# A change to a kernel

A Trainium2 kernel in raw Bass. Each change is traced through the code before it is run; then its result is given, and at the end why.

## The inputs

From the reference program:

~~~python
D_MODEL = 1024
BATCH = 1
SEQ = 512
DEPTH = 1
DEC_BATCH = 1
DEC_SEQ = 64
PAST_LEN = 1024
CHUNK = 64
D_MIX = D_MODEL
D_POOL = D_MIX // 2
POOL_WINDOWS = (2, 4, 8, 16)
N_POOL_GROUPS = len(POOL_WINDOWS)
POOL_GROUP_W = D_POOL // N_POOL_GROUPS
POOL_HIST = max(POOL_WINDOWS) - 1
D_FOX = D_MIX - D_POOL
FOX_HEADS = 8
FOX_HEAD_DIM = D_FOX // FOX_HEADS
Q_BLOCK = 128
N_MEM = 256
MEM_HEADS = 4
MEM_HEAD_DIM = D_MODEL // MEM_HEADS
D_FF = ((8 * D_MODEL // 3 + 127) // 128) * 128
CONV_W = 3
D_IN = D_POOL + 3 * D_FOX + FOX_HEADS
FORGET_BIAS = 3.0
EPS = 1e-6
kernel_name = 'hybrid_pool_fox_stream_encoder_step'
_drawn_inputs = setup_inputs
def setup_inputs(seed: int = 0) -> dict:
    key = jax.random.key(seed)
    ks = jax.random.split(key, 32)
    f32 = jnp.float32
    nrm = lambda k, shape, s: jax.random.normal(k, shape, f32) * s
    inp = {
        'x_prompt': nrm(ks[0], (BATCH, SEQ, D_MODEL), 1.0),
        'x_sample': nrm(ks[1], (DEC_BATCH, DEC_SEQ, D_MODEL), 1.0),
        'cache_fox_k': nrm(ks[2], (DEPTH, DEC_BATCH, PAST_LEN, FOX_HEADS, FOX_HEAD_DIM), 1.0),
        'cache_fox_v': nrm(ks[3], (DEPTH, DEC_BATCH, PAST_LEN, FOX_HEADS, FOX_HEAD_DIM), 1.0),
        'cache_fox_logf': jax.nn.log_sigmoid(FORGET_BIAS + nrm(ks[4], (DEPTH, DEC_BATCH, PAST_LEN, FOX_HEADS), 1.0)),
        'state_pool': nrm(ks[5], (DEPTH, DEC_BATCH, POOL_HIST, D_POOL), 1.0),
        'state_ffn_conv': nrm(ks[6], (DEPTH, DEC_BATCH, CONV_W - 1, D_FF), 1.0),
        'cache_mem_k': nrm(ks[7], (DEPTH, DEC_BATCH, N_MEM, MEM_HEADS, MEM_HEAD_DIM), 1.0),
        'cache_mem_v': nrm(ks[8], (DEPTH, DEC_BATCH, N_MEM, MEM_HEADS, MEM_HEAD_DIM), 1.0),
        'mem_prompt': nrm(ks[9], (BATCH, N_MEM, D_MODEL), 1.0),
        'g_mix': 1.0 + nrm(ks[10], (DEPTH, D_MODEL), 0.05),
        'w_in': nrm(ks[11], (DEPTH, D_MODEL, D_IN), D_MODEL ** -0.5),
        'b_f': FORGET_BIAS + nrm(ks[12], (DEPTH, FOX_HEADS), 0.5),
        'w_pool': nrm(ks[13], (DEPTH, N_POOL_GROUPS, POOL_GROUP_W, POOL_GROUP_W), POOL_GROUP_W ** -0.5),
        'pool_scale': 1.0 + nrm(ks[14], (DEPTH, D_POOL), 0.1),
        'w_o': nrm(ks[15], (DEPTH, D_MIX, D_MODEL), D_MIX ** -0.5),
        'g_xq': 1.0 + nrm(ks[16], (DEPTH, D_MODEL), 0.05),
        'g_mkv': 1.0 + nrm(ks[17], (DEPTH, D_MODEL), 0.05),
        'w_mq': nrm(ks[18], (DEPTH, D_MODEL, D_MODEL), D_MODEL ** -0.5),
        'w_mk': nrm(ks[19], (DEPTH, D_MODEL, D_MODEL), D_MODEL ** -0.5),
        'w_mv': nrm(ks[20], (DEPTH, D_MODEL, D_MODEL), D_MODEL ** -0.5),
        'w_mo': nrm(ks[21], (DEPTH, D_MODEL, D_MODEL), D_MODEL ** -0.5),
        'g_ffn': 1.0 + nrm(ks[22], (DEPTH, D_MODEL), 0.05),
        'w_up': nrm(ks[23], (DEPTH, D_MODEL, 2 * D_FF), D_MODEL ** -0.5),
        'conv_w': nrm(ks[24], (DEPTH, CONV_W, D_FF), CONV_W ** -0.5),
        'conv_b': nrm(ks[25], (DEPTH, D_FF), 0.01),
        'w_down': nrm(ks[26], (DEPTH, D_FF, D_MODEL), D_FF ** -0.5),
        'g_final': 1.0 + nrm(ks[27], (D_MODEL,), 0.05),
    }
    return inp
def setup_inputs(seed=0):
    import zlib
    import numpy as np
    out = dict(_drawn_inputs(seed))
    spreads = {}
    factors = {'cache_fox_logf': 3.535, 'g_xq': 8.0, 'conv_b': 8.0}
    for name, (base, spread) in spreads.items():
        noise = np.random.default_rng([zlib.crc32(name.encode()), seed]).standard_normal(out[name].shape)
        drawn = base * np.exp(spread * noise) if base else spread * noise
        out[name] = __import__('jax').numpy.asarray(drawn.astype(out[name].dtype))
    for name, factor in factors.items():
        out[name] = (out[name] * factor).astype(out[name].dtype)
    return out
~~~

## The kernel

This version passes the check below. Parts that the changes do not touch are left out, as marked.

~~~python
from contextlib import ExitStack
import concourse.bass as bass
from concourse import mybir
from concourse.alu_op_type import AluOpType as ALU
ACT = mybir.ActivationFunctionType
F32 = mybir.dt.float32
F32R = mybir.dt.float32r
X = mybir.AxisListType.X
P = 128
EPS = 1e-6
MASKED = -1e30
DMA_SCRATCH = 3072
# ... lines 13 to 26 left out
def build(nc, a, o):
    TP, D = a["x_prompt"].shape[1:]
    TS = a["x_sample"].shape[1]
    T = TP + TS
    H = T // 2
    KT = D // P
# ... lines 33 to 39 left out
    MEM, MH, MD = a["cache_mem_k"].shape[2:]
    MT = MEM // P
# ... lines 42 to 49 left out
    assert sum(c[1] for c in CHUNKS) == NF
    W_V, W_QK, W_U, W_O, W_MK, W_MQ, W_MV, W_MO = 0, 4, 12, 16, 24, 32, 40, 48
    A_QK, A_U, A_POOL, A_O, A_MQ, A_MO = 0, 8, 12, 16, 24, 32
    W_UP, W_DOWN, A_UP, A_DOWN = [], [], [], []
    w_all, a_all = 56, 40
    for _, nf in CHUNKS:
# ... lines 56 to 76 left out
    with ctx:
# ... lines 78 to 80 left out
        at = {}
        here = [0]
        def place(name, shape, dtype=F32):
            size = 4
            for s in shape[1:]:
                size *= s
            at[name] = here[0]
            here[0] += (size + 31) // 32 * 32
            assert here[0] <= slab_bytes, (name, here[0], slab_bytes)
            return nc.alloc_sbuf_tensor_at(name, shape, dtype, offset=slab_at + at[name])
# ... lines 91 to 94 left out
        a_hi, a_lo = (x[:, 0:KT * T].rearrange("p (k t) -> p k t", k=KT) for x in flat_a)
        flat_b = [place(f"b_{s}", [P, KT * T + P - TS], F32R) for s in ("hi", "lo")]
        b_hi, b_lo = (x[:, 0:KT * T].rearrange("p (k t) -> p k t", k=KT) for x in flat_b)
        ident = place("ident", [P, P])
# ... lines 99 to 143 left out
        here[0] = at["decay_p"]
# ... lines 145 to 155 left out
        here[0] = at["prob_p"]
        v_out = place("v_out", [P, NT + 1, DFOX])
        z = place("z", [HEADS, T])
        z_abs = place("z_abs", [HEADS, T])
        z_min = place("z_min", [HEADS, T])
# ... lines 161 to 164 left out
        assert here[0] <= at["wf_raw"]
        here[0] = phase
        x_t = place("x_t", [P, KT, T])
        mem_at = here[0]
        mem_hi = place("mem_hi", [P, KT, MEM], F32R)
        mem_lo = place("mem_lo", [P, KT, MEM], F32R)
        here[0] = mem_at
        diff_hi = place("diff_hi", [P, 2, T], F32R)
        diff_lo = place("diff_lo", [P, 2, T], F32R)
        here[0] = at["mem_lo"] + 4 * KT * MEM
        gate_tok = place("gate_tok", [P, NT + 1, HEADS])
        assert here[0] <= at["k_new"]
        here[0] = at["decay_p"]
        sum_a = place("sum_a", [P, U_S + TS])
        sum_b = place("sum_b", [P, U_S + TS])
        diff = place("diff", [P, 2, T])
        pool_tok = place("pool_tok", [NHIST, 2, DPOOL])
        assert here[0] <= at["pt_hi"]
        here[0] = at["decay_p"]
        mem_squares = place("mem_squares", [P, MT, D])
        assert here[0] <= at["pool_tok"]
        here[0] = at["pt_hi"]
# ... lines 187 to 190 left out
        assert here[0] <= at["prob_s"]
        here[0] = at["prob_s"]
        x_again = place("x_again", [P, NT + 1, D])
        assert here[0] <= at["u_all"]
        here[0] = slab_bytes - 3 * 4 * T - 96
        gained = place("gained", [P, T])
# ... lines 197 to 202 stand in the diff
        mp = place("mp", [P, 2, 4, MEM])
        mpt_hi = place("mpt_hi", [P, MT, TP], F32R)
        mpt_lo = place("mpt_lo", [P, MT, TP], F32R)
        here[0] = mem_at + 2 * 4 * KT * MEM
        kv_tok = place("kv_tok", [P, MT, D])
        mk_hi = place("mk_hi", [P, 2, KT, MEM], F32R)
        mk_lo = place("mk_lo", [P, 2, KT, MEM], F32R)
        mv_hi = place("mv_hi", [P, 2, MT, D], F32R)
        mv_lo = place("mv_lo", [P, 2, MT, D], F32R)
        assert here[0] <= tail, (here[0], tail)
        here[0] = mem_at
# ... lines 214 to 216 left out
        up_b = place("up_b", [P, T])
# ... lines 218 to 220 left out
        hidden = place("hidden", [P, T])
# ... lines 222 to 226 left out
        ps = [ctx.enter_context(nc.psum_tensor(f"ps{n}", [P, 2, 512], F32)) for n in range(4)]
        ACC, SC, OB = ps[0:2], ps[2], ps[3]
# ... lines 229 to 270 left out
        kv_out, kv_free, kv_hi = sem("kv_out"), sem("kv_free"), sem("kv_hi")
        kv_lo, cached_lo = sem("kv_lo"), sem("cached_lo")
# ... lines 273 to 275 left out
        ms_done, ms_max, ms_exp, ms_prob = sem("ms_done"), sem("ms_max"), sem("ms_exp"), sem("ms_prob")
        mt_done, mt_hi, mt_ready = sem("mt_done"), sem("mt_hi"), sem("mt_ready")
        mo_done, mo_hi, mo_ready = sem("mo_done"), sem("mo_hi"), sem("mo_ready")
# ... lines 279 to 287 left out
        block = ctx.enter_context(nc.Block())
        def halves(acc):
            return acc[:, :, 0:H]
        def by_half(x):
            return x.rearrange("p (h t) -> p h t", h=2)
        def three(mm, out, w, x, first, last):
# ... lines 294 to 302 stand in the diff
                    for h in range(2):
                        mm = nc.tensor.matmul(acc[:, h, 0:H], w[slot][:, c], x[:, k, h * H:h * H + H],
                                              start=(k == 0 and w is w_hi and x is x_hi),
                                              stop=(k == total - 1 and w is w_lo))
            if feature_tiles[-1] == total - 1:
                mm.then_inc(weight_used, 1)
        def round_weights(eng, n, slot):
            eng.wait_ge(weight_landed[slot], (n // 2) * 16 + 16 if isinstance(n, int) else n * 8 + (16 - 8 * slot))
            if not isinstance(n, int) or n >= 2:
                eng.wait_ge(weight_used, n - 1)
            nc.scalar.activation(w_hi[slot][:], w_raw[slot][:], ACT.Copy).then_inc(weight_hi_ready, 1)
        def rest_of_weights(eng, n, slot):
            eng.wait_ge(weight_hi_ready, n + 1)
            nc.vector.tensor_tensor(w_lo[slot][:], w_raw[slot][:], w_hi[slot][:].bitcast(F32),
                                    ALU.subtract).then_inc(weight_lo_ready, 1)
        def minus(out, x, hi):
            return nc.vector.tensor_tensor(out, x, hi, ALU.subtract)
        def scaled_minus(out, x, scale, hi):
            return nc.vector.scalar_tensor_tensor(out, x, scale, hi, ALU.mult, ALU.subtract)
        def f32(x):
            return x.bitcast(F32)
# ... lines 324 to 368 left out
        U_ORDER = [3, 2, 1, 0]
# ... lines 370 to 381 left out
        def output_pieces(n):
            j, m = divmod(n, OUTPUTS)
            bank = OB[:, m % 2]
            k = GROUPS + j
            if m < 2:
                r = slice(m * DH, m * DH + DH)
                return [(lambda x, r=r: x[r, k, 0:TP], bank[r, :])]
            return [(lambda x, h=h: x[h * DH:h * DH + DH, k, TP:T],
                     bank[h * DH:h * DH + DH, h * DH:h * DH + TS]) for h in range(2)]
        def window(engine, g, after):
            src, end = u_all[:, g, :], U_S + TS
            for k in range(g + 1):
                dst, lo = (sum_a, sum_b)[k % 2], 2 ** (k + 1) - 1
                ins = engine.tensor_tensor(dst[:, lo:end], src[:, lo:end], src[:, lo - 2 ** k:end - 2 ** k], ALU.add)
# ... lines 396 to 403 left out
        def take_turns(eng, copy, w, which):
            for n in which:
# ... lines 406 to 410 left out
                if kind == "k":
                    r = P if m < NT else TS
                    ins = copy(k_tok[0:r, m, :], bank[0:r, :])
                elif kind == "u":
                    ins = copy(pool_tok[:, m, :], bank[0:NHIST, :])
                elif kind == "f":
                    for t in range(NT + 1):
                        r = P if t < NT else TS
                        ins = copy(gate_tok[0:r, t, :], bank[0:r, t * HEADS:t * HEADS + HEADS])
                elif kind == "x":
                    ins = copy(x_t[:, m, 0:TP], bank)
# ... lines 422 to 435 stand in the diff
        def _(sp):
            sp.dma_start(rows_in[0:KT, 0, :], a["g_mix"][0].rearrange("(k p) -> k p", p=P)).then_inc(g_mix_landed, 16)
            for t in (NT, 0, 1, 2, 3):
                x = a["x_prompt"][0, t * P:t * P + P, :] if t < NT else a["x_sample"][0]
                sp.dma_start(x_tok[0:x.shape[0], t, :], x).then_inc(x_landed[t], 16)
            sp.dma_start(rows_in[0:3 * NF, 1, :], a["conv_w"][0].rearrange("j (f p) -> (j f) p", p=P)).then_inc(more_rows_landed, 16)
# ... lines 442 to 444 left out
            def load(n, slot, source, shape=None):
                if not isinstance(n, int) or n >= 2:
                    sp.wait_ge(weight_lo_ready, n - 1)
                dst = w_raw[slot][:]
                if shape is not None:
                    dst = dst[:, 0:shape[0] * shape[1]].rearrange("p (k c) -> p k c", k=shape[0])
                sp.dma_start(dst, source).then_inc(weight_landed[slot], 16)
            v_cols = slice(DPOOL + 2 * DFOX, DPOOL + 3 * DFOX)
# ... lines 453 to 469 left out
            def by_columns(n0, w, k=KT, off=(0, P), step=2 * P, rounds=KT // 2):
                source = w.rearrange(cols_k, p=P)
                with sp.Fori(0, rounds) as i:
                    for c in range(2):
                        load(i * 2 + (n0 + c), c, source[:, :, bass.ds(i * step + off[c], P)], (k, P))
            def by_rows(n0, w, r0, rounds):
                with sp.Fori(0, rounds) as i:
# ... lines 477 to 494 left out
        def _(pool):
# ... lines 496 to 513 left out
            for x in flat_a + flat_b:
                nc.gpsimd.memset(f32(x[:, KT * T:]), 0.0).then_inc(consts_ready, 1)
# ... lines 516 to 581 left out
            pool.wait_ge(kv_out, 2)
# ... lines 583 to 586 left out
            pool.wait_ge(kv_out, 4)
            pool.dma_start(o["mem_v_prompt"][0, 0].rearrange("(t p) h d -> p t (h d)", p=P), kv_tok[:]).then_inc(stored, 16)
            pool.wait_ge(stored, 16 * 10)
            pool.wait_ge(kv_lo, 1)
            pool.dma_start(kv_tok[:], a["cache_mem_v"][0, 0].rearrange("(t p) h d -> p t (h d)", p=P)).then_inc(cv_landed, 16)
            for t in range(MT):
                pool.wait_ge(kv_hi, 2 + t)
                nc.gpsimd.tensor_tensor(mv_lo[:, 1, t, :], kv_tok[:, t, :], f32(mv_hi[:, 1, t, :]),
                                        ALU.subtract).then_inc(cached_lo, 1)
# ... lines 596 to 601 left out
        def _(act):
# ... lines 603 to 606 left out
            def copy(out, x, scale=1.0):
                return nc.scalar.activation(out, x, ACT.Copy, scale=scale)
# ... lines 609 to 619 left out
            copy(a_hi[:, :, TP:T], x_gained_s[:]).then_inc(hs_hi_ready, 1)
            round_weights(act, 0, 0)
            for k in range(KT):
# ... lines 623 to 625 left out
                copy(a_hi[:, k, 0:TP], (SC[:, 1], OB[:, 0])[k % 2], g_mix[:, k:k + 1]).then_inc(h_hi_ready, 1)
# ... lines 627 to 630 left out
            copy(wf_hi[:, :, 0:HEADS], wf_raw[:]).then_inc(wf_hi_ready, 1)
# ... lines 632 to 634 left out
            for t in (NT, 0, 1, 2, 3):
# ... lines 636 to 638 left out
                copy(v_out[0:r, t, :], bank).then_inc(v_copied, 1)
# ... lines 640 to 643 left out
            def finish_q(j):
                n, b, acc = W_QK + 2 * j, j % 2, ACC[0]
# ... lines 646 to 654 left out
            def finish_k(j):
                n, b, acc = W_QK + 2 * j + 1, j % 2, ACC[j == 0]
                act.wait_ge(weight_used, n + 1)
                copy(by_half(k_hi[:, b, :]), halves(acc))
                copy(by_half(k_new[:, j, :]), halves(acc)).then_inc(qk_hi_ready, 1)
# ... lines 660 to 663 left out
            for s in range(STEPS):
# ... lines 665 to 668 left out
                if e == 6 and j < PAIRS:
# ... lines 670 to 672 left out
                    copy(vc_hi[:], vc_raw[:]).then_inc(vc_hi_ready, 1)
# ... lines 674 to 686 left out
                for t in turns_of(s):
                    what = TURNS[t]
                    act.wait_ge(turn_done, t + 1)
                    if what[0] == "K":
                        if what[1] >= 1:
                            act.wait_ge(scores_done, ENTRIES * what[1])
                        copy(kc_hi[:, what[2] * 512:what[2] * 512 + 512], TB[t % 2]).then_inc(turn_hi_ready, 1)
                    else:
# ... lines 695 to 698 left out
                        copy(pt_hi[0:rows, t % 2, 0:width], TB[t % 2][0:rows, 0:width]).then_inc(turn_hi_ready, 1)
# ... lines 700 to 710 left out
            def pool_operand(n):
# ... lines 712 to 714 left out
                copy(diff_hi[:, n % 2, :], diff[:, n % 2, :]).then_inc(diff_hi_ready, 1)
            def pool_result(n):
                g = U_ORDER[n]
                act.wait_ge(pool_done, n + 1)
                copy(by_half(b_hi[:, g, :]), halves(ACC[n % 2]), pool_scale[:, g:g + 1]).then_inc(pool_hi_ready, 1)
# ... lines 720 to 723 left out
            copy(wp_hi[:], wp_raw[:]).then_inc(wp_hi_ready, 1)
# ... lines 725 to 740 left out
            for q in range(4):
                n = len(MISCS) - 4 + q
                act.wait_ge(misc_turned, n + 1)
                for c in range(2):
                    k = 2 * q + c
                    ins = copy(mem_hi[:, k, :], MISC[n % 4][:, c * MEM:c * MEM + MEM], g_mkv[:, k:k + 1])
                ins.then_inc(misc_taken[0], 1)
            def residual_steps(w0, first, sums):
                with act.Fori(0, KT // 2) as i:
                    for c in range(2):
                        k = i * 2 + c
                        round_weights(act, k + (w0 + 2), c)
                        act.wait_ge(gained_ready, k + (first + 1))
                        copy((a_hi if first == 0 else b_hi)[:, bass.ds(k, 1), :].rearrange("p k t -> p (k t)"),
                             gained[:]).then_inc(act_hi_ready, 1)
                        act.wait_ge(sum_ready, k + sums)
                        nc.scalar.activation(squares[:], x_t[:, bass.ds(k, 1), :].rearrange("p k t -> p (k t)"),
# ... lines 758 to 768 left out
            root(1, ACC[1])
            act.wait_ge(mem_stat_dve, 1)
            act.wait_ge(stored, 16 * 8)
            for t in range(MT):
                copy(kv_tok[:, t, :].rearrange("p (b c) -> p b c", b=2), (SC, OB)[t][:], stat[:, 20 + t:21 + t]).then_inc(kv_out, 1)
            with act.Fori(0, KT // 2) as i:
                for c in range(2):
                    k = i * 2 + c
                    round_weights(act, k + (W_MQ + 2), c)
                    act.wait_ge(acc_free, k + (A_MQ + 1))
                    copy(b_hi[:, bass.ds(k, 1), :].rearrange("p k t -> p (k t)"), gained[:], MSCALE).then_inc(mq_hi, 1)
            def memory_keys(s):
                for q in range(4):
# ... lines 782 to 788 stand in the diff
                                               bias=stat[0:r, 28 + q:29 + q], accum_out=stat[0:r, 32 + q:33 + q])
                ins.then_inc(ms_exp, 1)
            for k in range(KT):
                round_weights(act, W_MV + 2 + k, k % 2)
                if k in (0, 3):
                    memory_keys(k // 3)
                if k == 5:
                    exponentials_of(0)
            act.wait_ge(weight_used, W_MV + KT)
            for t in range(MT):
                bank = (SC, OB)[t]
                copy(kv_tok[:, t, :].rearrange("p (b c) -> p b c", b=2), bank[:], stat[:, 20 + t:21 + t]).then_inc(kv_out, 1)
            act.wait_ge(kv_out, 4)
            copy(mv_hi[:, 0], kv_tok[:]).then_inc(kv_hi, 1)
# ... lines 803 to 819 stand in the diff
            root(2, SC)
            nc.scalar.activation(stat[:, 60:61], stat[:, 61:62], ACT.Silu)
            for k, (f0, nf) in enumerate(CHUNKS):
                with act.Fori(0, nf) as i:
                    round_weights(act, i * 2 + (W_UP[k] + 2), 0)
                    act.wait_ge(gate_ready, i + (f0 + 1))
# ... lines 826 to 831 left out
                    copy(a_hi[:, bass.ds(i, 1), :].rearrange("p k t -> p (k t)"), hidden[:]).then_inc(hidden_hi, 1)
# ... lines 833 to 837 left out
            copy(conv_tok[:], MISC[0][0:4 * NF, 0:P]).then_inc(conv_tok_ready, 1)
# ... lines 839 to 847 left out
        def _(dve):
# ... lines 849 to 853 left out
            bank = OB[:, 1]
# ... lines 855 to 869 left out
            minus(a_lo[:, :, TP:T], x_gained_s[:], f32(a_hi[:, :, TP:T])).then_inc(hs_lo_ready, 1)
            rest_of_weights(dve, 0, 0)
            for k in range(KT):
# ... lines 873 to 875 left out
                scaled_minus(a_lo[:, k, 0:TP], (SC[:, 1], OB[:, 0])[k % 2], g_mix[:, k:k + 1],
                             f32(a_hi[:, k, 0:TP])).then_inc(h_lo_ready, 1)
# ... lines 878 to 880 left out
            minus(wf_lo[:, :, 0:HEADS], wf_raw[:], f32(wf_hi[:, :, 0:HEADS])).then_inc(wf_ready, 1)
            dve.wait_ge(consts_ready, 10)
            nc.vector.tensor_copy(ident_r[:], ident[:]).then_inc(masks_split, 1)
# ... lines 884 to 897 left out
            for n, t in enumerate((NT, 0, 1, 2, 3)):
                bank = (ACC[t // 2][:, t % 2] if t < NT else SC[0:TS, 0])
                lo, hi = (v_lo[:, t, :], v_hi[:, t, :]) if t < NT else (own_lo[:], own_hi[:])
                dve.wait_ge(v_copied, n + 1)
                minus(lo, bank, f32(hi)).then_inc(v_free, 1)
            dve.wait_ge(gate_done, 1)
            nc.vector.tensor_scalar(by_half(z[:]), OB[0:HEADS, :, 0:H], b_f[:], None, add).then_inc(gate_dve, 1)
# ... lines 905 to 910 left out
            nc.vector.tensor_copy(log_s[:, 0:PAST].rearrange("h (b t) -> h b t", b=2), SC[0:HEADS]).then_inc(gate_dve, 1)
            nc.vector.tensor_copy(log_s[:, PAST:KEYS], logf[:, TP:T]).then_inc(gate_dve, 1)
# ... lines 913 to 915 left out
            def finish_q(j):
                b, acc = j % 2, ACC[0]
# ... lines 918 to 924 left out
            def finish_k(j):
                b, acc = j % 2, ACC[j == 0]
                dve.wait_ge(qk_hi_ready, 2 * j + 2)
                minus(by_half(k_lo[:, b, :]), halves(acc), by_half(f32(k_hi[:, b, :]))).then_inc(acc_free, 1)
            def finish_u(n, slot):
                g, acc = U_ORDER[n], ACC[slot]
# ... lines 931 to 933 left out
                nc.vector.tensor_copy(u_all[:, g, U_S:U_S + TS], acc[:, 1, TP - H:H]).then_inc(acc_free, 1)
# ... lines 935 to 938 left out
            for s in range(STEPS):
# ... lines 940 to 971 left out
                if e == 7 and j < PAIRS:
                    dve.wait_ge(vc_hi_ready, j + 1)
                    minus(vc_lo[:], vc_raw[:], f32(vc_hi[:])).then_inc(vc_ready, 1)
# ... lines 975 to 980 left out
                for t in turns_of(s):
                    what = TURNS[t]
                    dve.wait_ge(turn_hi_ready, t + 1)
                    if what[0] == "K":
                        c = slice(what[2] * 512, what[2] * 512 + 512)
                        minus(kc_lo[:, c], TB[t % 2], f32(kc_hi[:, c])).then_inc(turn_ready, 1)
# ... lines 987 to 998 left out
            def mix(n):
                g = U_ORDER[n]
                w = 2 ** (g + 1)
                total, u, d = (sum_a, sum_b)[g % 2], u_all[:, g, :], diff[:, n % 2, :]
# ... lines 1003 to 1016 left out
            def mixed_low(n):
                dve.wait_ge(diff_hi_ready, n + 1)
                minus(diff_lo[:, n % 2, :], diff[:, n % 2, :], f32(diff_hi[:, n % 2, :])).then_inc(diff_lo_ready, 1)
# ... lines 1020 to 1029 left out
            minus(wp_lo[:], wp_raw[:], f32(wp_hi[:])).then_inc(wp_ready, 1)
# ... lines 1031 to 1057 left out
            def residual_steps(w0, first, gain, lo, hi):
                nc.vector.memset(square_sum[:], 0.0).then_inc(sum_ready, 1)
                with dve.Fori(0, KT // 2) as i:
                    for c in range(2):
                        k = i * 2 + c
                        rest_of_weights(dve, k + (w0 + 2), c)
                        dve.wait_ge(weight_used, k + (w0 + 1))
                        x = flat(x_t, k)
                        nc.vector.tensor_tensor(by_half(x), by_half(x), halves(ACC[c]), add).then_inc(acc_free, 1)
                        dve.wait_ge(acc_free, k + ((A_O if first == 0 else A_MO) + 1))
                        nc.vector.tensor_tensor(gained[:], x, gain[:, bass.ds(k, 1)].to_broadcast([P, T]),
                                                mult).then_inc(gained_ready, 1)
                        dve.wait_ge(act_hi_ready, k + (first + 1))
                        minus(flat(lo, k), gained[:], f32(flat(hi, k)))
                        dve.wait_ge(squared, k + (first + 1))
                        nc.vector.tensor_tensor(square_sum[:], square_sum[:], squares[:], add).then_inc(sum_ready, 1)
# ... lines 1074 to 1078 left out
            residual_steps(W_O, 0, g_xq, a_lo, a_hi)
# ... lines 1080 to 1086 left out
            with dve.Fori(0, KT // 2) as i:
                for c in range(2):
# ... lines 1089 to 1092 left out
                    nc.vector.tensor_tensor(by_half(gained[:]), halves(ACC[c]), by_half(inv_rms[:]), mult).then_inc(acc_free, 1)
                    dve.wait_ge(mq_hi, k + 1)
                    scaled_minus(flat(b_lo, k), gained[:], MSCALE, f32(flat(b_hi, k))).then_inc(mq_ready, 1)
            def memory_keys(s):
                for q in range(4):
                    dve.wait_ge(mk_hi_done, 4 * s + q + 1)
                    k = slice(2 * q, 2 * q + 2)
# ... lines 1100 to 1111 stand in the diff
                    ins = nc.vector.tensor_scalar(mp[0:r, s % 2, q, :], mp[0:r, s % 2, q, :],
                                                  stat[0:r, 36 + q:37 + q], None, mult)
                ins.then_inc(ms_prob, 1)
            for k in range(KT):
                rest_of_weights(dve, W_MV + 2 + k, k % 2)
                if k in (0, 3):
                    memory_keys(k // 3)
                if k == 5:
                    maxima(0)
                    normalise(0)
            dve.wait_ge(kv_hi, 1)
            minus(mv_lo[:, 0], kv_tok[:], f32(mv_hi[:, 0])).then_inc(kv_lo, 1)
# ... lines 1124 to 1140 stand in the diff
            root(2)
            dve.wait_ge(rms_ready, 2)
            for k, (f0, nf) in enumerate(CHUNKS):
                with dve.Fori(0, nf) as i:
                    f = i + f0
                    fc = bass.ds(f, 1)
                    rest_of_weights(dve, i * 2 + (W_UP[k] + 2), 0)
                    dve.wait_ge(weight_used, i * 2 + (W_UP[k] + 1))
                    acc = ACC[0]
                    nc.vector.tensor_tensor(gate[:, 2:2 + H], acc[:, 0, 0:H], inv_rms[:, 0:H], mult)
                    nc.vector.tensor_tensor(gate[:, 2 + H:2 + TP], acc[:, 1, 0:TP - H], inv_rms[:, H:TP], mult)
                    nc.vector.tensor_tensor(gate[:, GAP + 2:TE], acc[:, 1, TP - H:H], inv_rms[:, TP:T], mult).then_inc(acc_free, 1)
# ... lines 1153 to 1166 left out
                    nc.vector.tensor_tensor(by_half(up_b[:]), halves(ACC[1]), by_half(inv_rms[:]), mult).then_inc(acc_free, 1)
# ... lines 1168 to 1170 left out
                    nc.vector.tensor_tensor(hidden[:, TP:T], silu[:, GAP:GAP + TS], up_b[:, TP:T], mult).then_inc(hidden_ready, 1)
                    dve.wait_ge(hidden_hi, f + 1)
                    minus(flat(a_lo, i), hidden[:], f32(flat(a_hi, i))).then_inc(hidden_free, 1)
                    rest_of_weights(dve, i * 2 + (W_UP[k] + 3), 1)
                def down(k_, n, c):
                    dve.wait_ge(weight_used, n + 1)
                    x = flat(x_t, k_)
                    nc.vector.tensor_tensor(by_half(x), by_half(x), halves(ACC[c]), add).then_inc(acc_free, 1)
# ... lines 1179 to 1195 left out
        def _(pe):
            mm, turn = nc.tensor.matmul, nc.tensor.transpose
# ... lines 1198 to 1200 left out
            turn(bank[:, 0:KT], rows_in[0:KT, 0, :], ident[0:KT, 0:KT]).then_inc(cols_turned, 1)
# ... lines 1202 to 1260 left out
            for s in range(STEPS):
# ... lines 1262 to 1318 left out
                if 0 <= g < N_ENTRIES:
# ... lines 1320 to 1333 left out
                    for c in range(n_k):
                        at_c = n_0 + c
                        for vx, px in ((0, pt_hi), (0, pt_lo), (1, pt_hi)):
                            if eg < 2 * NT:
                                v, pp = (v_hi, v_lo)[vx][:, c, feats], px[:, t % 2, c * P:c * P + P]
                            elif eg < ENTRIES - 1:
                                v, pp = (vc_hi, vc_lo)[vx][:, at_c, :], px[:, t % 2, c * P:c * P + P]
                            else:
                                v, pp = (own_hi, own_lo)[vx][:, feats], px[0:TS, t % 2, 0:P]
# ... lines 1343 to 1360 left out
            def misc_turn(n):
# ... lines 1362 to 1366 left out
                if kind == "k":
                    r = P if m < NT else TS
                    for j in range(PAIRS):
                        ins = turn(bank[0:r, j * P:j * P + P], k_new[:, j, m * P:m * P + r], ident[:])
                elif kind == "u":
                    end = (NHIST + TP, U_S + TS)[m]
                    for g in range(GROUPS):
                        ins = turn(bank[0:NHIST, g * P:g * P + P], u_all[:, g, end - NHIST:end], ident[:])
                elif kind == "f":
                    for t in range(NT + 1):
                        r = P if t < NT else TS
                        ins = turn(bank[0:r, t * HEADS:t * HEADS + HEADS], logf[:, t * P:t * P + r], ident[0:HEADS, 0:HEADS])
                elif kind == "x":
                    pe.wait_ge(misc_landed, 16 * (NT + 1))
                    for t in range(NT):
                        ins = turn(bank[:, t * P:t * P + P], x_again[:, t, m * P:m * P + P], ident[:])
                elif kind == "xs":
                    for k in range(KT):
                        ins = turn(bank[:, k * TS:k * TS + TS], x_again[0:TS, NT, k * P:k * P + P], ident[0:TS, 0:TS])
                else:
                    pe.wait_ge(mem_landed, 16)
                    for c in range(2):
                        for t in range(MT):
                            ins = turn(bank[:, c * MEM + t * P:c * MEM + t * P + P],
                                       mem_tok[:, t, (2 * m + c) * P:(2 * m + c) * P + P], ident[:])
# ... lines 1392 to 1398 left out
            pool_map(2)
            pool_map(3)
            for n in MIDDLE:
                misc_turn(n)
            def mean(n, value, bank):
                pe.wait_ge(sum_ready, value)
# ... lines 1405 to 1418 stand in the diff
                project(c, b_hi, b_lo, ACC[c], range(KT), KT)
                if c == 0:
                    for n in LATE:
                        misc_turn(n)
            project_all(W_O + 2, A_O + 2, b_hi, b_lo, rounds=KT // 2 - 1)
            def memory_tile(n, slot, k, first, last):
                pe.wait_ge(weight_lo_ready, n + 1)
                for t in range(MT):
                    for h in range(2):
                        for x, w in ((mem_hi, w_hi), (mem_lo, w_hi), (mem_hi, w_lo)):
                            ins = mm((SC, OB)[t][:, h], x[:, k, t * P:t * P + P], w[slot][:, h * 512:h * 512 + 512],
                                     start=(first and x is mem_hi and w is w_hi), stop=(last and w is w_lo))
# ... lines 1431 to 1435 left out
            mean(1, KT + 1, ACC[1])
            for k in range(KT // 2, KT):
                memory_tile(W_MK + k, k % 2, k, False, k == KT - 1)
            project_all(W_MQ, A_MQ, a_hi, a_lo, second=(root_done, 1))
            def memory_keys(s):
                pe.wait_ge(acc_free, A_MQ + KT)
                if s == 0:
                    pe.wait_ge(kv_out, 2)
# ... lines 1444 to 1446 left out
                for q in range(4):
                    for c in range(2):
                        for t in range(MT):
                            ins = turn(ACC[q // 2][:, q % 2, c * MEM + t * P:c * MEM + t * P + P],
                                       kv_tok[:, t, (2 * q + c) * P:(2 * q + c) * P + P], ident[:])
                    ins.then_inc(mk_turned, 1)
            def scores(s):
# ... lines 1454 to 1463 stand in the diff
            for k in range(KT):
                memory_tile(W_MV + k, k % 2, k, k == 0, k == KT - 1)
                if k in (0, 3):
                    memory_keys(k // 3)
                if k == 5:
# ... lines 1469 to 1515 stand in the diff
                for f in range(KT):
                    if c == 0:
                        pe.wait_ge(sum_ready, KT + 2 + f + 1)
                    project(c, b_hi, b_lo, ACC[c], [f], KT)
                if c == 0:
                    mean(2, 2 * KT + 2, SC)
            for k, (f0, nf) in enumerate(CHUNKS):
                project_all(W_UP[k] + 2 * (k == 0), A_UP[k] + 2 * (k == 0), b_hi, b_lo, rounds=nf - (k == 0))
                pe.wait_ge(hidden_free, f0 + nf)
                project_all(W_DOWN[k], A_DOWN[k], a_hi, a_lo, total=nf, ready=(hidden_free, f0 + nf + 1))
            turn(MISC[0][0:4 * NF, 0:P], a_last[:].rearrange("p s f -> p (s f)"), ident[:]).then_inc(conv_turned, 1)
            pe.wait_ge(acc_free, a_all)
            for t in range(NT + 1):
# ... lines 1529 to 1533 left out
                for k in range(KT):
                    ins = turn(final_bank(t)[0:r, k // 4, k % 4 * P:k % 4 * P + P], x_t[:, k, t * P:t * P + r], ident[:])
# ... lines 1536 to 1539 left out
def declare(nc, shapes):
    a = {n: nc.dram_tensor(f"in_{n}", shapes[n], F32, kind="ExternalInput").ap() for n in _INS}
    depth, batch, past, heads, dh = shapes['cache_fox_k']
    _, tp, d = shapes['x_prompt']
# ... lines 1544 to 1565 left out
~~~

## The check

Each version is built for the chip and then run in the instruction-level simulator with its race detector on. The run must end, and the outputs must be finite and agree with the reference within bounds. A version can fail by a data race, a semaphore race, a deadlock, NaN or inf, wrong values, a read of memory that it has not written, or a refusal by the build. The simulator fills memory that was never written with NaN and refuses most reads of bytes that still belong to an earlier tile.

## Change 1, to the kernel above

~~~diff
--- before.py
+++ after.py
@@ -197,6 +197,12 @@
         squares = place("squares", [P, T])
         square_sum = place("square_sum", [P, T])
         tail = at["gained"]
+        here[0] = at["gained"]
+        spt_hi = place("spt_hi", [P, MT, MH * TS], F32R)
+        assert here[0] <= at["squares"]
+        here[0] = at["squares"]
+        spt_lo = place("spt_lo", [P, MT, MH * TS], F32R)
+        assert here[0] <= at["square_sum"]
         here[0] = at["a_hi"]
         mem_tok = place("mem_tok", [P, MT, D])
         here[0] = mem_at
@@ -294,9 +300,9 @@
             mm(out, w[0], x[0], start=first, stop=False)
             mm(out, w[0], x[1], start=False, stop=False)
             return mm(out, w[1], x[0], start=False, stop=last)
-        def project(slot, x_hi, x_lo, acc, feature_tiles, total, ready=None):
+        def project(slot, x_hi, x_lo, acc, feature_tiles, total, ready=None, late=1):
             for k in feature_tiles:
-                if ready is not None and k == total - 1:
+                if ready is not None and k == total - late:
                     nc.tensor.wait_ge(*ready)
                 c = slice(k * P, k * P + P)
                 for w, x in ((w_hi, x_hi), (w_hi, x_lo), (w_lo, x_hi)):
@@ -422,14 +428,20 @@
                 else:
                     ins = copy(x_t[:, :, TP:T], bank.rearrange("p (k t) -> p k t", k=KT))
                 ins.then_inc(misc_taken[w], 1)
+        SAMPLE = MH - 1
+        def head_of(s):
+            return min(s, MH - 1)
         def memory_scores(s):
-            return (ACC[1], SC)[s % 2]
+            return (ACC[1], SC, ACC[0])[2 * s % 3]
         def memory_bank(m):
-            if m < MH:
-                return ACC[0][:]
-            return ACC[0][:, 0].rearrange("p (k t) -> p k t", k=KT)
+            return (ACC[1], SC, ACC[0])[(2 * m + 2) % 3]
+        def memory_result(m):
+            bank = memory_bank(m)
+            return bank[:, 0].rearrange("p (k t) -> p k t", k=KT) if m == SAMPLE else bank[:]
         def memory_output(x, m):
-            return x[:, 2 * m:2 * m + 2, 0:TP] if m < MH else x[:, :, TP:T]
+            return x[:, :, TP:T] if m == SAMPLE else x[:, 2 * head_of(m):2 * head_of(m) + 2, 0:TP]
+        def turned_probs(m):
+            return (spt_hi, spt_lo, MH * TS) if m == SAMPLE else (mpt_hi, mpt_lo, TP)
         def final_bank(t):
             return ps[(t + 1) % 4]
         @block.sync
@@ -782,7 +794,7 @@
                     act.wait_ge(mk_turned, 4 * s + q + 1)
                     copy(mk_hi[:, s, 2 * q:2 * q + 2, :], ACC[q // 2][:, q % 2].rearrange("p (k m) -> p k m", k=2)).then_inc(mk_hi_done, 1)
             def exponentials_of(s):
-                r = P if s < MH else TS
+                r = TS if s == SAMPLE else P
                 act.wait_ge(ms_max, s + 1)
                 for q in range(4):
                     ins = nc.scalar.activation(mp[0:r, s % 2, q, :], memory_scores(s)[0:r, q // 2, q % 2 * MEM:q % 2 * MEM + MEM], ACT.Exp,
@@ -803,17 +815,17 @@
             for s in range(MH + 1 + 2):
                 if 1 <= s <= MH:
                     exponentials_of(s)
+                if 1 <= s <= MH + 1:
+                    m = s - 1
+                    hi, _, w = turned_probs(m)
+                    act.wait_ge(mt_done, m + 1)
+                    copy(hi[:], OB[:, :, 0:w]).then_inc(mt_hi, 1)
                 if s >= 2:
                     m = s - 2
                     act.wait_ge(mo_done, m + 1)
-                    copy(memory_output(a_hi, m), memory_bank(m)).then_inc(mo_hi, 1)
-                if 1 <= s <= MH + 1:
-                    m = s - 1
-                    w = TP if m < MH else MH * TS
-                    act.wait_ge(mt_done, m + 1)
-                    copy(mpt_hi[:, :, 0:w], OB[:, :, 0:w]).then_inc(mt_hi, 1)
-                if s in (3, 4):
-                    t = s - 3
+                    copy(memory_output(a_hi, m), memory_result(m)).then_inc(mo_hi, 1)
+                if s in (2, 3):
+                    t = s - 2
                     act.wait_ge(cv_landed, 16)
                     copy(mv_hi[:, 1, t, :], kv_tok[:, t, :]).then_inc(kv_hi, 1)
             residual_steps(W_MO, KT, KT + 2)
@@ -1100,12 +1112,12 @@
                     minus(mk_lo[:, s, k, :], ACC[q // 2][:, q % 2].rearrange("p (k m) -> p k m", k=2),
                           f32(mk_hi[:, s, k, :])).then_inc(mk_ready, 1)
             def maxima(s):
-                r = P if s < MH else TS
+                r = TS if s == SAMPLE else P
                 dve.wait_ge(ms_done, s + 1)
                 after(nc.vector.tensor_reduce(stat[0:r, 24:28], memory_scores(s)[0:r].rearrange("p b (q m) -> p (b q) m", q=2), X, ALU.max))
                 nc.vector.tensor_scalar(stat[0:r, 28:32], stat[0:r, 24:28], -1.0, None, mult).then_inc(ms_max, 1)
             def normalise(s):
-                r = P if s < MH else TS
+                r = TS if s == SAMPLE else P
                 dve.wait_ge(ms_exp, s + 1)
                 after(nc.vector.reciprocal(stat[0:r, 36:40], stat[0:r, 32:36]))
                 for q in range(4):
@@ -1124,17 +1136,17 @@
             for s in range(MH + 1 + 2):
                 if 1 <= s <= MH:
                     maxima(s)
+                if 1 <= s <= MH + 1:
+                    m = s - 1
+                    hi, lo, w = turned_probs(m)
+                    dve.wait_ge(mt_hi, m + 1)
+                    minus(lo[:], OB[:, :, 0:w], f32(hi[:])).then_inc(mt_ready, 1)
+                if 1 <= s <= MH:
+                    normalise(s)
                 if s >= 2:
                     m = s - 2
                     dve.wait_ge(mo_hi, m + 1)
-                    minus(memory_output(a_lo, m), memory_bank(m), f32(memory_output(a_hi, m))).then_inc(mo_ready, 1)
-                if 1 <= s <= MH + 1:
-                    m = s - 1
-                    w = TP if m < MH else MH * TS
-                    dve.wait_ge(mt_hi, m + 1)
-                    minus(mpt_lo[:, :, 0:w], OB[:, :, 0:w], f32(mpt_hi[:, :, 0:w])).then_inc(mt_ready, 1)
-                if 1 <= s <= MH:
-                    normalise(s)
+                    minus(memory_output(a_lo, m), memory_result(m), f32(memory_output(a_hi, m))).then_inc(mo_ready, 1)
             residual_steps(W_MO, KT, g_ffn, b_lo, b_hi)
             nc.vector.memset(gate[:, 0:2], 0.0)
             nc.vector.memset(hidden[:], 0.0).then_inc(hidden_free, 1)
@@ -1405,14 +1417,14 @@
                 for h in range(2):
                     ins = mm(bank[:, h, 0:H], mean_w[:], square_sum[:, h * H:h * H + H], start=True, stop=True)
                 ins.then_inc(mean_done, 1)
-            def project_all(w0, a0, x_hi, x_lo, total=KT, rounds=KT // 2, ready=None, second=None):
+            def project_all(w0, a0, x_hi, x_lo, total=KT, rounds=KT // 2, ready=None, late=1, second=None):
                 with pe.Fori(0, rounds) as i:
                     for c in range(2):
                         pe.wait_ge(weight_lo_ready, i * 2 + (w0 + c + 1))
                         pe.wait_ge(acc_free, i * 2 + (a0 + c - 1))
                         if c == 1 and second is not None:
                             pe.wait_ge(*second)
-                        project(c, x_hi, x_lo, ACC[c], range(total), total, ready)
+                        project(c, x_hi, x_lo, ACC[c], range(total), total, ready, late)
             pe.wait_ge(acc_free, A_O)
             for c in range(2):
                 pe.wait_ge(weight_lo_ready, W_O + c + 1)
@@ -1454,10 +1466,10 @@
                 for q in range(4):
                     out = memory_scores(s)[:, q // 2, q % 2 * MEM:q % 2 * MEM + MEM]
                     for f in range(2):
-                        k = 2 * (s if s < MH else q) + f
-                        col = k * T + (q * P if s < MH else TP)
+                        k = 2 * (q if s == SAMPLE else head_of(s)) + f
+                        col = k * T + (TP if s == SAMPLE else q * P)
                         for x, kk in ((0, mk_hi), (0, mk_lo), (1, mk_hi)):
-                            ins = mm(out, flat_b[x][:, col:col + P], kk[:, s // MH, k, :],
+                            ins = mm(out, flat_b[x][:, col:col + P], kk[:, int(s == SAMPLE), k, :],
                                      start=(f == 0 and x == 0 and kk is mk_hi), stop=(f == 1 and x == 1))
                 ins.then_inc(ms_done, 1)
             pe.wait_ge(kv_out, 2)
@@ -1469,47 +1481,53 @@
                     pe.wait_ge(mq_ready, KT)
                     pe.wait_ge(mk_ready, 8)
                     scores(0)
-            for s in range(MH + 1 + 2):
-                if 1 <= s <= MH:
-                    if s >= 2:
-                        pe.wait_ge(ms_exp, s - 1)
-                    if s == 1:
-                        pe.wait_ge(kv_out, 4)
-                    scores(s)
-                if s >= 2:
-                    m = s - 2
-                    pe.wait_ge(mt_ready, m + 1)
-                    if m < MH:
-                        pe.wait_ge(kv_lo, 1)
+            def memory_turn(m):
+                pe.wait_ge(ms_prob, m + 1)
+                if m >= 1:
+                    pe.wait_ge(mt_ready, m)
+                w, r = (TS, TS) if m == SAMPLE else (P, P)
+                for b in range(MT):
+                    for q in range(4):
+                        ins = turn(OB[:, b, q * w:q * w + w], mp[0:r, m % 2, q, b * P:b * P + P], ident[0:r, 0:r])
+                ins.then_inc(mt_done, 1)
+            def memory_values(m):
+                pe.wait_ge(mt_ready, m + 1)
+                if m == SAMPLE:
+                    pe.wait_ge(cached_lo, MT)
+                else:
+                    pe.wait_ge(kv_lo, 1)
+                if m < MH:
+                    pe.wait_ge(ms_exp, m + 2)
+                else:
+                    pe.wait_ge(mo_ready, m - 2)
+                hi, lo, _ = turned_probs(m)
+                for f in range(2 * MH if m == SAMPLE else 2):
+                    if m == SAMPLE:
+                        out, k = memory_bank(m)[:, 0, f * TS:f * TS + TS], f
+                        c = slice(f // 2 * TS, f // 2 * TS + TS)
                     else:
-                        pe.wait_ge(cached_lo, MT)
-                    if m >= 1:
-                        pe.wait_ge(mo_ready, m)
-                    for f in range(2 if m < MH else 2 * MH):
-                        if m < MH:
-                            out, c, k = ACC[0][:, f], slice(0, TP), 2 * m + f
-                        else:
-                            out, k = ACC[0][:, 0, f * TS:f * TS + TS], f
-                            c = slice(f // 2 * TS, f // 2 * TS + TS)
-                        for b in range(MT):
-                            for v, pp in ((mv_hi, mpt_hi), (mv_hi, mpt_lo), (mv_lo, mpt_hi)):
-                                ins = mm(out, v[:, m // MH, b, k * P:k * P + P], pp[:, b, c],
-                                         start=(b == 0 and v is mv_hi and pp is mpt_hi), stop=(b == MT - 1 and v is mv_lo))
-                    ins.then_inc(mo_done, 1)
-                if 1 <= s <= MH + 1:
-                    m = s - 1
-                    pe.wait_ge(ms_prob, m + 1)
-                    if m >= 1:
-                        pe.wait_ge(mt_ready, m)
+                        out, c, k = memory_bank(m)[:, f], slice(0, TP), 2 * head_of(m) + f
                     for b in range(MT):
-                        for q in range(4):
-                            if m < MH:
-                                ins = turn(OB[:, b, q * P:q * P + P], mp[:, m % 2, q, b * P:b * P + P], ident[:])
-                            else:
-                                ins = turn(OB[:, b, q * TS:q * TS + TS], mp[0:TS, m % 2, q, b * P:b * P + P], ident[0:TS, 0:TS])
-                    ins.then_inc(mt_done, 1)
-            pe.wait_ge(mo_ready, MH + 1)
-            project_all(W_MO, A_MO, a_hi, a_lo)
+                        for v, pp in ((mv_hi, hi), (mv_hi, lo), (mv_lo, hi)):
+                            ins = mm(out, v[:, int(m == SAMPLE), b, k * P:k * P + P], pp[:, b, c],
+                                     start=(b == 0 and v is mv_hi and pp is hi), stop=(b == MT - 1 and v is mv_lo))
+                ins.then_inc(mo_done, 1)
+            scores(1)
+            pe.wait_ge(kv_out, 4)
+            memory_turn(0)
+            for s in range(2, MH + 1):
+                if s == 3:
+                    pe.wait_ge(ms_exp, 1)
+                elif s >= 4:
+                    pe.wait_ge(mo_ready, s - 3)
+                scores(s)
+                memory_values(s - 2)
+                memory_turn(s - 1)
+            memory_turn(MH)
+            memory_values(SAMPLE)
+            memory_values(MH)
+            pe.wait_ge(mo_ready, MH)
+            project_all(W_MO, A_MO, a_hi, a_lo, ready=(mo_ready, MH + 1), late=2)
             for c in range(2):
                 pe.wait_ge(weight_lo_ready, W_UP[0] + c + 1)
                 pe.wait_ge(acc_free, A_UP[0] + c - 1)
~~~

### Trace

1. Hunks in order.
- 197: places `spt_hi` over `gained` and `spt_lo` over `squares`.
- 294: `project` gets `late`; the `ready` wait sits at `k == total - late`.
- 422: sample becomes item 3 and prompt head 3 becomes item 4. Scores and results rotate over ACC[1], SC, ACC[0], and turned probabilities get their own tiles for the sample.
- 782, 803: ACT row counts; the `mt_hi` copy goes before `mo_hi`; `mv_hi[:, 1]` copies move to trips 2 and 3.
- 1100, 1124: the same for DVE, with `normalise` before the result subtraction.
- 1405: `project_all` passes `late` on.
- 1454: `scores` indices by SAMPLE.
- 1469: PE order rewritten as `memory_turn`, `memory_values`, `scores`; touches `ms_exp`, `ms_prob`, `mt_ready`, `mo_ready`, `kv_out`, `kv_lo`, `cached_lo`.

2. Space. T = 576, so `gained` and `squares` are 2304 bytes each, a multiple of 32. `spt_hi` is 2·256·4 = 2048 bytes, so both asserts hold. `here[0]` is then reset by `here[0] = at["a_hi"]`, and `tail` was taken earlier.

3. Banks, by `2 * s % 3`. Scores: 0→ACC[1], 1→ACC[0], 2→SC, 3→ACC[1], 4→ACC[0]. Results, by `(2 * m + 2) % 3`: 0→ACC[0], 1→SC, 2→ACC[1], 3→ACC[0], 4→SC. Turns always use OB.

4. Is each bank free when PE writes it?
- `scores(1)` to ACC[0]: its last user is `memory_keys`. `pe.wait_ge(mk_ready, 8)` came before `scores(0)`, and DVE's subtraction follows ACT's copy. Free.
- `memory_turn(0)` to OB follows `pe.wait_ge(kv_out, 4)`, the last read of the V sums. `scores(2)` to SC follows it too.
- `memory_values(0)` to ACC[0] waits `ms_exp` 2, so exp(1) has read its scores, and maxima(1) preceded exp(1).
- `scores(3)` to ACC[1] waits `ms_exp` 1.
- `memory_values(1)` to SC waits `ms_exp` 3.
- `scores(4)` to ACC[0] waits `mo_ready` 1, the result of item 0.
- `memory_values(2)` to ACC[1] waits `ms_exp` 4.
- `memory_values(3)` to ACC[0] waits `ms_exp` 5.
- `memory_values(4)` to SC waits `mo_ready` 2, the result of item 1.
- OB: `memory_turn(m)` waits `mt_ready` m.
The Trainium skill's PSUM page says two engines in one bank and quadrant at once collide. The readers here are ordered: for results and turned probabilities ACT copies, increments, then DVE subtracts; for scores DVE takes the maxima, increments `ms_max`, then ACT takes the exponentials. No overlap remains.

5. Is `mp` overwritten under a reader? exp(s) writes `mp[s % 2]`, last read by `memory_turn(s-2)`. ACT's trip s-1 waits `mt_done` s-1, which is the count of turn(s-2): exp(2) has seen 1, exp(3) has seen 2, exp(4) has seen 3. `mp[:, 1]` lies over `mem_hi` tiles 4 to 7, but exp(1) needs `scores(1)`, issued after every V tile, and the tensor-engine page states that matmuls complete in program order. Closed.

6. Is `mpt_hi` overwritten while `memory_values` still reads it? turn(1), turn(2) and turn(3) follow values(0), values(1) and values(2) on PE. turn(4) is issued before values(3), which would be fatal with one shared tile; however values(3) reads `spt_hi`/`spt_lo`, and item 4 writes `mpt`, last read by values(2). The separate tiles close it.

7. Are the bytes of `gained` and `squares` dead at item 3? The last use of `gained` is DVE's `scaled_minus(flat(b_lo, k), gained[:], ...)`, before any `ms_prob`. ACT's write of `spt_hi` waits `mt_done` 4, behind `ms_prob` 4. `squares` was last read by DVE in the first residual; DVE writes `spt_lo` after `mt_hi` 4, behind `mt_done` 4 and `ms_prob` 4. Afterwards, DVE rewrites `gained` only after `mo_hi` 5, and ACT rewrites `squares` after `mo_done` 5, both later than values(3). Both tiles are fully written, 2×256 columns, before values(3) waits `mt_ready` 4.

8. Deadlock, by hand.
- PE: scores(1); turn(0) on `ms_prob` 1 from the V loop. DVE trip 1: maxima(1), then `mt_hi` 1, then normalise(1), giving `ms_prob` 2. ACT trip 1: exp(1), copy.
- PE: scores(2), values(0) (`mt_ready` 1, `ms_exp` 2), turn(1) (`ms_prob` 2). ACT trip 2: exp(2) on `ms_max` 3, copy on `mt_done` 2, result on `mo_done` 1. DVE: maxima(2), `mt_ready` 2, normalise(2), `mo_ready` 1.
- PE trip 3: scores(3), values(1) (`ms_exp` 3), turn(2) (`ms_prob` 3). DVE reaches `mo_hi` 2 after ACT's `mo_done` 2.
- PE trip 4: scores(4) on `mo_ready` 1, values(2) on `ms_exp` 4, turn(3) on `ms_prob` 4. DVE trip 4 gives `mt_ready` 4 and `ms_prob` 5.
- turn(4), then values(3) on `mt_ready` 4 and `ms_exp` 5. Trip 5 gives `mt_ready` 5 and `mo_ready` 4. values(4) follows; trip 6 gives `mo_ready` 5.
Every wait is fed by work already issuable.

9. The earlier `cv_landed` wait: ACT blocks in trip 2 until Pool loads `cache_mem_v`. Pool needs `kv_out` 4, `stored` 160 and `kv_lo` 1. ACT makes `kv_out` 4 before the loop, and DVE makes `kv_lo` before its loop. The two printed memory stores come after `kv_out` 2 and 4. Some Pool lines are left out; nothing printed ties them to ACT trips 2 or 3. `kv_hi` 2 and 3 come in the order Pool expects, and `cached_lo` 2 precedes values(3).

10. `stat` columns: maxima(s) follows normalise(s-1) on DVE, and normalise waits `ms_exp` s. exp(s) writes 32:36 after `ms_max` s+1, behind the reciprocal of s-1. The reciprocal stays wrapped in `after`. Sample rows are 0:64 in maxima, exp, normalise and turn alike.

11. Indices. Scores for s = 3: k = 2q+f, col = k·576+512, key slot 1; for k = 7 the 128 columns run into the zeroed tail of `flat_b`. For s = 4, `head_of` is 3, so k = 6, 7 with key slot 0. Results: m = 3 uses ACC[0][:, 0] as 8×64 into `x[:, :, TP:T]`; m = 4 goes to tiles 6:8. Value slot is 1 only for m = 3. Successive `start` groups in one bank are each complete before the next begins, so clearing bits harms no sum.

12. Final projection. `mo_ready` 4 covers the results in ACC[0] (item 3) and ACC[1] (item 2). Tiles 0 to 5 need prompt heads 0 to 2 and the sample columns of item 3, all in by 4. Tiles 6 and 7 need item 4: `late=2` puts the wait for 5 at k = 6. Down projections keep `late=1`. W_MO's first two weights are rounded by the V loop, slots W_MV+8 and W_MV+9.

13. Operands: F32R tiles written by ACT copy and DVE subtract, used as moving operands; transposes use `ident[0:r, 0:r]` with r = 128 or 64. Nothing illegal appears.

14. Weighing: no fault was found. The riskiest access is turn(4) ahead of values(3), closed by `turned_probs` giving the sample its own tiles; next is values(4) into SC, closed by `pe.wait_ge(mo_ready, m - 2)`. The remaining doubt is in left-out Pool lines. The version is expected to pass.

Verdict before the run: it passes the check (chance of passing: 90 in 100).

### Result

The version passed the check.

## Why change 1 passed

A near version failed with a data race:

~~~text
PsumBankConflict: PSUM bank conflict (core 0): PE WRITE(ps3) and the earlier Activation READ(ps3) both use PSUM bank 6, partitions 0-31, and nothing orders them: the earlier instruction is Activation instruction #286 and engine PE is only synchronized with Activation instructions through #282.
Prior Instruction I-1312 : ACT Activation out=[dt.float32@kv_tok_144_set+1024:[[2048, 128], [1, 1024]]] in=[dt.float32@ps3_set:[[1024, 128], [1, 1024]], 0, dt.float32@stat_74_set+21:[[64, 128], [1, 1]], 0] func=ActivationFunctionType.Copy  update:S[kv_out]++1
[cut]
~~~

From that version to this one:

~~~diff
--- before.py
+++ after.py
@@ -1514,11 +1514,10 @@
                 ins.then_inc(mo_done, 1)
             scores(1)
+            pe.wait_ge(kv_out, 4)
             memory_turn(0)
             for s in range(2, MH + 1):
-                if s == 2:
-                    pe.wait_ge(kv_out, 4)
-                elif s == 3:
+                if s == 3:
                     pe.wait_ge(ms_exp, 1)
-                else:
+                elif s >= 4:
                     pe.wait_ge(mo_ready, s - 3)
                 scores(s)
~~~

The easiest place to break is the first write to OB after the V projection. ACT drains those sums with `copy(kv_tok[:, t, :]...` from SC, then OB, taking `kv_out` to 3 and 4. `memory_turn(0)` then transposes into OB. Its own waits do not cover that drain: `ms_prob` 1 comes from normalise(0), which waits `ms_exp` 1, and ACT issues exp(0) at k == 5, before both copies. `pe.wait_ge(kv_out, 4)` ahead of `memory_turn(0)` supplies the order.

The near version waited only at s == 2, after that turn. Its message names ps3 (OB), bank 6, and a Copy into `kv_tok` at +1024 with `stat` +21, which is the t = 1 copy. PE knew ACT only through #282, likely the last exp of item 0: two weight roundings and two copies lead to #286.

Before the change `kv_out` 4 was waited at s == 1, ahead of `scores(1)` and so of turn(0). Now `scores(1)` may run earlier because it writes ACC[0].

The deciding rule is the checker's message: two engines' accesses to one PSUM bank and quadrant need an order. The PSUM page agrees, calling an overlap on the chip `PSUM_COLLISION`. The near version on a chip: not run.

The trace in hindsight. The forecast was right. Step 4 decided it: turn(0) into OB follows `kv_out` 4, the line the near version had placed too late. Step 8's walk passes over that wait but states nothing wrong about it. Step 9 is false in "The two printed memory stores come after `kv_out` 2 and 4": one store is printed, `mem_v_prompt` after `kv_out` 4; what follows `kv_out` 2 is left out. Step 9 also rested on left-out Pool lines, and the run settles that doubt for the simulator: no cycle arises. The other recounts hold: bank rotation, `ms_exp` m + 2, `mo_ready` values, and 4544 + 128 = 4672 columns.

To carry over. When a PE order is rewritten so a PSUM bank gets a new first writer, check that a wait covering the bank's last reader stands before that write; a wait on an earlier instruction of the same reading engine does not cover its later reads.
